# A change to a kernel

A Trainium2 kernel in Tile. Each change is traced through the code before it is run; then its result is given, and at the end why.

## The inputs

From the reference program:

~~~python
D_MODEL = 1024
BATCH = 1
SEQ = 512
DEPTH = 2
DEC_BATCH = 1
DEC_SEQ = 32
PAST_LEN = 1024
CHUNK = 64
Q_BLOCK = 128
GMLP_CHUNK = 128
D_A = D_MODEL // 4
N_A_HEADS = 4
A_HEAD = D_A // N_A_HEADS
D_B = D_MODEL // 2
N_B_HEADS = 8
V_DIM = D_B // N_B_HEADS
NOPE_DIM = 64
ROPE_DIM = 32
Q_LORA = 384
KV_LORA = 256
ROPE_THETA = 10000.0
ATTN_SCALE = (NOPE_DIM + ROPE_DIM) ** -0.5
D_C = D_MODEL // 4
N_C_BLOCKS = 4
C_HEAD = D_C // N_C_BLOCKS
LRU_CONV = 4
LRU_C = 8.0
D_MIX = D_A + D_B + D_C
IN_SPLITS = (D_A, D_A, Q_LORA, KV_LORA, ROPE_DIM, D_C, D_C)
D_IN = sum(IN_SPLITS)
D_FF = 2816
FFN_CONV = 3
ALPHA = (2.0 * DEPTH) ** 0.25
BETA = (8.0 * DEPTH) ** -0.25
LN_EPS = 1e-5
RMS_EPS = 1e-6
kernel_name = "hymba_style_gmlp_mla_rglru_streaming_step"
~~~

The reference program's inputs, by name, type and shape:

~~~text
x_prompt: float32 [1, 512, 1024]
x_sample: float32 [1, 32, 1024]
cache_kv_latent: float32 [2, 1, 1024, 256]
cache_k_rope: float32 [2, 1, 1024, 32]
state_lru_h: float32 [2, 1, 256]
state_lru_conv: float32 [2, 1, 3, 256]
state_ffn_conv: float32 [2, 1, 2, 5632]
ln1_g: float32 [2, 1024]
ln1_b: float32 [2, 1024]
ln2_g: float32 [2, 1024]
ln2_b: float32 [2, 1024]
w_in: float32 [2, 1024, 1696]
w_o: float32 [2, 1024, 1024]
gmlp_w_s: float32 [2, 4, 128, 128]
gmlp_b_s: float32 [2, 4, 128]
mla_q_norm_g: float32 [2, 384]
mla_w_uq: float32 [2, 384, 768]
mla_kv_norm_g: float32 [2, 256]
mla_w_uk: float32 [2, 256, 8, 64]
mla_w_uv: float32 [2, 256, 8, 64]
lru_conv_w: float32 [2, 4, 256]
lru_conv_b: float32 [2, 256]
lru_w_r: float32 [2, 4, 64, 64]
lru_b_r: float32 [2, 256]
lru_w_i: float32 [2, 4, 64, 64]
lru_b_i: float32 [2, 256]
lru_lam: float32 [2, 256]
ffn_w_up: float32 [2, 1024, 5632]
ffn_conv_w: float32 [2, 3, 5632]
ffn_conv_b: float32 [2, 5632]
ffn_w_down: float32 [2, 2816, 1024]
~~~

## The kernel

This version passes the check below. Parts that the changes do not touch are left out, as marked.

~~~python
from contextlib import ExitStack
import concourse.bass as bass
import concourse.tile as tile
from concourse import mybir
from concourse._compat import with_exitstack
F32 = mybir.dt.float32
F32R = mybir.dt.float32r
BF16 = mybir.dt.bfloat16
AF = mybir.ActivationFunctionType
ALU = mybir.AluOpType
AX = mybir.AxisListType
DEPTH = 2
D = 1024
SEQ = 512
DEC = 32
PAST = 1024
W = 548
HW = 274
S0 = 516
PG = 552
D_FF = 2816
# ... lines 22 to 25 left out
SCALE = 96 ** -0.5
# ... lines 27 to 33 left out
C_BS = 59
NVA = 63
C_NG1 = 63
C_NG2 = 71
F_W = 0
F_B = 132
F_ST = 176
NVF = 264
@with_exitstack
def trunk_kernel(ctx: ExitStack, tc: tile.TileContext, i, o, k):
    nc = tc.nc
# ... lines 45 to 51 stand in the diff
        return psum.tile([128, 512], F32, tag=tag, name=name, bufs={"ps": 5, "ss": 3}[tag])
    def const(shape, dt, name, bufs=1):
        return pool.tile(shape, dt, tag=name, name=name, bufs=bufs)
    def act(out, in_, func=AF.Copy, **kw):
        nc.scalar.activation(out=out, in_=in_, func=func, **kw)
    def tt(out, a, b, op, e=None):
        (e or nc.vector).tensor_tensor(out=out, in0=a, in1=b, op=op)
    def stt(out, a, s, b, op0, op1):
        nc.vector.scalar_tensor_tensor(out=out, in0=a, scalar=s, in1=b, op0=op0, op1=op1)
    def tsc(out, a, s1, s2, op0, op1=None, e=None):
        if op1 is None:
            (e or nc.vector).tensor_scalar(out=out, in0=a, scalar1=s1, scalar2=None, op0=op0)
        else:
            (e or nc.vector).tensor_scalar(out=out, in0=a, scalar1=s1, scalar2=s2, op0=op0, op1=op1)
    def split(hi, lo, src):
        act(hi, src)
        tt(lo, src, hi.bitcast(F32), ALU.subtract)
    def mm3(ps, lh, ll, rh, rl, start, stop):
        nc.tensor.matmul(ps, lh, rh, start=start, stop=False)
        nc.tensor.matmul(ps, lh, rl, start=False, stop=False)
        nc.tensor.matmul(ps, ll, rh, start=False, stop=stop)
    def load_w(src, kk, cols, name):
        wr = pool.tile([128, kk, cols], F32, tag="wr", name=name + "r", bufs=BUFS["wr"])
        nc.sync.dma_start(out=wr, in_=src)
        return wr
    def split_w(wr, kk, cols, name):
        wh = pool.tile([128, kk, cols], F32R, tag="wh", name=name + "h", bufs=BUFS["wh"])
        wl = pool.tile([128, kk, cols], F32R, tag="wl", name=name + "l", bufs=BUFS["wl"])
        split(wh, wl, wr)
        return wh, wl
    def weights(src, kk, cols, name):
        return split_w(load_w(src, kk, cols, name), kk, cols, name)
# ... lines 84 to 90 left out
    trim = const([128, 128], F32, "trim")
    nc.sync.dma_start(out=trim, in_=k["tri"])
    ropeq = const([128, 2, W], F32, "ropeq")
    nc.sync.dma_start(out=ropeq, in_=k["ropeq"])
    ropek = const([128, 2, 5, 32], F32, "ropek")
    nc.sync.dma_start(out=ropek, in_=k["ropek"])
    ones = const([128, 128], F32, "ones")
    nc.vector.memset(ones, 1.0)
    mrow = const([1, 128], BF16, "mrow")
    nc.vector.memset(mrow[:, 0:64], 1.0)
# ... lines 101 to 110 stand in the diff
    X = [[const([128, W], F32R, f"x{s}{m}") for m in range(8)] for s in ("h", "l")]
    XH, XL = X
    xd = [dram.tile([8, 128, W], F32, tag=f"xd{l}", name=f"xd{l}") for l in range(DEPTH)]
    def vec_stage(l):
        va = const([128, NVA + 16], F32, "va", 2)
        vf = const([128, NVF], F32, "vf", 1)
        kvg = const([128, 256], F32, "kvg", 1)
        nc.sync.dma_start(out=kvg, in_=i["mla_kv_norm_g"][l].rearrange("(o d) -> o d", o=1).to_broadcast([128, 256]))
        st = page("vst", tag="pp")
        ra = st[0:NVA, 0:128]
        r0 = 0
# ... lines 122 to 126 left out
        for nm in ("ln1_g", "ln1_b", "ln2_g", "ln2_b", "mla_q_norm_g"):
            put(i[nm][l].rearrange("(r p) -> r p", p=128))
        put(i["lru_conv_w"][l].rearrange("j (r p) -> (j r) p", p=128))
        for nm in ("lru_conv_b", "lru_b_r", "lru_b_i", "lru_lam"):
# ... lines 131 to 140 left out
        sp = const([128, 12], F32, "sp", 2)
# ... lines 142 to 147 left out
        nc.vector.reciprocal(out=sp[:, 6:8], in_=sp[:, 6:8])
# ... lines 149 to 157 left out
        st2 = page("vst2", tag="pp")
# ... lines 159 to 207 left out
    HV = (slice(0, HW), slice(HW, W))
    def col_weights(src, kk, name, kper=8):
        res = []
        for c in range(0, kk, kper):
            n = min(kper, kk - c)
            wh, wl = weights(src[128 * c:128 * (c + n)].rearrange("(k p) c -> p k c", p=128), n, 128, name)
            for j in range(n):
                res.append((wh, wl, j))
        return res
    def mms(ws, kts, hv, hook=None):
        bs = [bank("mm") for _ in ws]
        nk = len(kts)
        for j in range(nk):
            for b, w in zip(bs, ws):
                wh, wl, ci = w[j]
                rh, rl = kts[j]
                mm3(b[:, 0:HW], wh[:, ci, :], wl[:, ci, :], rh[:, HV[hv]], rl[:, HV[hv]], j == 0, j == nk - 1)
            if hook is not None and j == 2:
                hook()
        return [b[:, 0:HW] for b in bs]
# ... lines 228 to 236 stand in the diff
        sqs = [[page(f"sq{m}", tag="kb") for m in range(3)] for _ in range(2)]
        oc = const([128, 16], F32, "oc")
        def ev_xc(m, hv, ps):
            if hv == 0:
                act(xcb[m][:, 3:3 + HW], ps)
            else:
                act(xcb[m][:, 3 + HW:515], ps[:, 0:512 - HW])
                act(xcb[m][:, 518:550], ps[:, S0 - HW:HW])
        def ev_cq(m, hv, ps):
# ... lines 246 to 252 stand in the diff
        va, vf, kvg, sp4 = vecs[l] = vec_stage(l)
        for m in (1, 2):
            w = col_weights(win[:, 512 + 128 * m:640 + 128 * m], 8, f"wcq{m}")
            for hv in range(2):
# ... lines 257 to 263 stand in the diff
                nc.gpsimd.tensor_copy(out=x[:, 515 + j:516 + j], in_=va[:, C_CST + 2 * j + m:C_CST + 2 * j + m + 1])
            xc = page("xc", tag="pt")
            nc.gpsimd.memset(xc[:, 547:548], 0.0)
# ... lines 267 to 279 stand in the diff
            sq = [p[:, 0:HW] for p in sqs[hv]]
# ... lines 281 to 331 stand in the diff
            nc.vector.reciprocal(out=wq, in_=wq)
            act(r, r, AF.Sqrt, scale=4.0)
            tt(ig, ig, wq, ALU.mult)
            tt(ig, ig, r, ALU.mult)
            tsc(wq, wq, 2.0, -1.0, ALU.mult, ALU.add)
            hh = page("lh", tag="pt")
            nc.vector.tensor_tensor_scan(out=hh[:, 0:512], data0=wq[:, 0:512], data1=ig[:, 0:512], initial=0.0,
                                         op0=ALU.mult, op1=ALU.add)
# ... lines 340 to 346 left out
            tt(co[:, S0:W], hh[:, 515:547], co[:, S0:W], ALU.mult)
            cos_.append(co)
        for t in range(5):
            cs, n = tok(t)
            b = bank("kv")
            for j in range(8):
                wh, wl, ci = wkv[j]
                nc.tensor.matmul(b[0:n, 0:288], XH[j][:, cs], wh[:, ci, :], start=j == 0, stop=False)
# ... lines 355 to 363 stand in the diff
            act(junk[0:n, 0:256], b[0:n, 0:256], AF.Square, accum_out=sm[0:n, 0:1])
            tsc(sm[0:n, 1:2], sm[0:n, 0:1], 1.0 / 256, RMS_EPS, ALU.mult, ALU.add)
            rsqrt(sm[0:n, 2:3], sm[0:n, 1:2], sm[0:n, 3:4])
            stt(lat[0:n], b[0:n, 0:256], sm[0:n, 2:3], kvg[0:n], ALU.mult, ALU.mult)
            kr = krp[:, 96 * t:96 * t + 96]
            rt = const([128, 32], F32, "krt", 2)
            cosk, sink = ropek[0:n, 0, t, :], ropek[0:n, 1, t, :]
            nc.gpsimd.memset(kr[0:n, 0:64], 0.0)
            tt(kr[0:n, 64:96], b[0:n, 256:288], cosk, ALU.mult)
            tt(rt[0:n, 0:16], b[0:n, 272:288], sink[:, 0:16], ALU.mult)
            tt(rt[0:n, 16:32], b[0:n, 256:272], sink[:, 16:32], ALU.mult)
            tt(kr[0:n, 64:96], kr[0:n, 64:96], rt[0:n], ALU.add)
            if t < 4:
                nc.sync.dma_start(out=o[2][l, 0, 128 * t:128 * t + 128], in_=lat)
                nc.sync.dma_start(out=o[3][l, 0, 128 * t:128 * t + 128], in_=kr[:, 64:96])
            else:
# ... lines 380 to 387 stand in the diff
                for t in range(4):
                    transpose(b[:, 128 * t:128 * t + 128], lts[t][:, 128 * c:128 * c + 128])
                split(ckh[c][:, 0:512], ckl[c][:, 0:512], b)
# ... lines 391 to 482 stand in the diff
            gs = slice(128 * (pr % 2), 128 * (pr % 2) + 128)
            for hv in range(2):
# ... lines 485 to 543 stand in the diff
                for t in range(4):
                    c0 = 256 * (t % 2) + 128 * c
                    transpose(b[:, 128 * t:128 * t + 128], ga[t // 2][:, c0:c0 + 128])
                transpose(b2[:, 32 * c:32 * c + 32], ga[2][0:DEC, 128 * c:128 * c + 128])
                split(XH[c][:, 0:512], XL[c][:, 0:512], b)
                split(XH[c][:, S0:W], XL[c][:, S0:W], b2[:, 32 * c:32 * c + 32])
            b = bank("ocT")
            transpose(b[0:16, 0:128], oc)
            ocT = const([16, 128], F32, "ocT")
            act(ocT, b[0:16, 0:128])
            nc.sync.dma_start(out=o[4][l, 0].rearrange("(r p) -> r p", p=128), in_=ocT[0:2])
# ... lines 555 to 672 stand in the diff
            nc.vector.tensor_reduce(out=s[:, 3:4], in_=s[:, 0:3], axis=AX.X, op=ALU.max, negate=True)
            act(sp[g][0][:, 0:512], sp[g][0][:, 0:512], AF.Exp, bias=s[:, 3:4], accum_out=s[:, 5:6])
            act(sp[g][1][:, 0:544], sp[g][1][:, 0:544], AF.Exp, bias=s[:, 3:4], accum_out=s[:, 6:7])
            tt(s[:, 7:8], s[:, 5:6], s[:, 6:7], ALU.add)
# ... lines 677 to 721 stand in the diff
                split(XH[2 + pr][rs, S0:W], XL[2 + pr][rs, S0:W], b[rs, 64 * pr + 32 * j:64 * pr + 32 * j + 32])
    class LN:
        def __init__(self, xT, first_op, va, cg, cb, cng, spill, final):
            self.x, self.op, self.va, self.cg, self.cb, self.cng = xT, first_op, va, cg, cb, cng
            self.st = [None, None]
            self.spill = spill
            self.final = final
        def evac(self, m, hv, ps):
# ... lines 730 to 778 left out
        def stats(self, hv):
# ... lines 780 to 784 left out
            mu, v, rs, t = s, q, c, page("lnt", tag="kb")[:, 0:HW]
# ... lines 786 to 791 left out
        def apply(self, hv):
            va = self.va
            mu, rs, _ = self.st[hv]
# ... lines 795 to 812 left out
    def proj_ln(wsrc, kts, ln, name, kper, ns, pre):
# ... lines 814 to 821 left out
        for hv in range(2):
            ps = mms([w], kts, hv)[0]
# ... lines 824 to 834 left out
        for j in range(ns):
            ps = mms([ws[j]], kts, 1)[0]
# ... lines 837 to 840 left out
        def hook():
# ... lines 842 to 844 left out
    def wo_stage(l, va, pre):
# ... lines 846 to 855 left out
        nxt, hook = proj_ln(lambda m: i["w_o"][l, :, 128 * m:128 * m + 128], kts, ln, "wo", 8, 3, pre)
        return xT, nxt, hook
    def up_w(l, i_, s):
        c0 = D_FF * s + 128 * i_
        return col_weights(i["ffn_w_up"][l][:, c0:c0 + 128], 8, "wup", 8)
    def ffn(l, va, vf, xT, first, hook, pre):
# ... lines 862 to 865 left out
        for bl in range(NB):
# ... lines 867 to 898 left out
            if bl == 0:
                done = len(first)
                for hv in range(2):
                    ps = mms(first, KX, hv, hook if hv == 0 else None)
# ... lines 903 to 942 left out
        win = i["w_in"][l]
        return [col_weights(win[:, c:c + 128], 8, f"win{c}") for c in (1184, 1312, 512)]
    vecs = {}
    nxt, hook = [], None
# ... lines 947 to 949 left out
        va, vf, kvg, sp4 = vecs[l]
        xT, nxt, hook = wo_stage(l, va, lambda: [up_w(l, 0, 0), up_w(l, 0, 1), up_w(l, 1, 0)])
        nxt, hook = ffn(l, va, vf, xT, nxt, hook, (lambda: pre_in(l + 1)) if l + 1 < DEPTH else None)
# ... lines 953 to 977 left out
    ropeq = np.stack([np.tile(cos2.T, (4, 1)), np.tile(sin2.T, (4, 1))], 1) * f(SCALE)
    ropek = np.zeros((128, 2, 5, 32), f)
    for t in range(5):
        p0, n = (128 * t, 128) if t < 4 else (S0, DEC)
# ... lines 982 to 984 left out
    return dict(ident=np.eye(128, dtype=f), tri=tri, ropeq=np.ascontiguousarray(ropeq, f), ropek=ropek)
def kernel(**inputs):
# ... lines 987 to 1000 left out
    for n, shape in enumerate(_OUTS):
        outs.append(nc.dram_tensor(f"out_{n}_dram", shape, F32, kind="ExternalOutput").ap())
# ... lines 1003 to 1006 left out
~~~

## The check

Each version is built for the chip and then run in the instruction-level simulator with its race detector on. The run must end, and the outputs must be finite and agree with the reference within bounds. A version can fail by a data race, a semaphore race, a deadlock, NaN or inf, wrong values, a read of memory that it has not written, or a refusal by the build. The simulator fills memory that was never written with NaN and refuses most reads of bytes that still belong to an earlier tile. Tile gives a tile its slot at its first write; tiles of one tag take their slots in the order in which the code first writes them, while other ready work may be reordered; a deadlock over slots is found when the kernel is built.

## Change 1, to the kernel above

~~~diff
--- before.py
+++ after.py
@@ -45,7 +45,7 @@
     pool = ctx.enter_context(tc.tile_pool(name="sb", bufs=1))
     psum = ctx.enter_context(tc.tile_pool(name="ps", bufs=1, space=bass.MemoryType.PSUM))
     dram = ctx.enter_context(tc.tile_pool(name="dr", bufs=1, space=bass.MemoryType.DRAM))
-    BUFS = dict(pg=28, pt=12, kb=8, pp=6, wr=3, wh=5, wl=5)
+    BUFS = dict(pg=27, pt=12, kb=8, pp=6, cr=2, wr=3, wh=5, wl=5)
     def page(name, dt=F32, tag="pg"):
         return pool.tile([128, PG], dt, tag=tag, name=name, bufs=BUFS[tag])
     def bank(name, tag="ps"):
@@ -101,10 +101,9 @@
     nc.vector.memset(mrow[:, 64:128], 0.0)
     mcol = const([1, 64], BF16, "mcol")
     nc.vector.memset(mcol, -1e30)
-    QS = [const([128, 4, 64], F32R, f"QS{j}") for j in range(2)]
-    QR = [const([32, 8, 32], F32R, f"QR{j}") for j in range(2)]
-    for j in range(2):
-        nc.vector.memset(QS[j].bitcast(F32), 0.0)
+    QS = const([128, 4, 64], F32, "QS")
+    QR = const([32, 8, 32], F32, "QR")
+    nc.vector.memset(QS, 0.0)
     def transpose(out, in_):
         p = in_.shape[0]
         nc.tensor.transpose(out, in_, ident[0:p, 0:p])
@@ -228,9 +227,10 @@
     KX = [(XH[m], XL[m]) for m in range(8)]
     def tok(t):
         return (slice(128 * t, 128 * t + 128), 128) if t < 4 else (slice(S0, W), DEC)
+    def mm1(ps, a, b, start=True, stop=True):
+        nc.tensor.matmul(ps, a, b, start=start, stop=stop)
     def mixer(l, pre, hook):
         win = i["w_in"][l]
-        wx = pre
         xcb = [page(f"xcb{m}") for m in range(2)]
         gate = [page(f"gate{m}") for m in range(2)]
         cq = [page(f"cq{m}") for m in range(3)]
@@ -246,7 +246,7 @@
             act(cq[m][:, HV[hv]], ps)
             act(sqs[hv][m][:, 0:HW], ps, AF.Square)
         for hv in range(2):
-            ps = mms(wx, KX, hv, hook if hv == 0 else None)
+            ps = mms(pre, KX, hv, hook if hv == 0 else None)
             ev_xc(0, hv, ps[0])
             ev_xc(1, hv, ps[1])
             ev_cq(0, hv, ps[2])
@@ -257,7 +257,7 @@
                 ev_cq(m, hv, mms([w], KX, hv)[0])
         lru = []
         nc.vector.memset(oc, 0.0)
-        for m in range(2):
+        def lru_conv(m):
             x = xcb[m]
             nc.gpsimd.memset(x[:, 0:3], 0.0)
             for j in range(3):
@@ -267,13 +267,10 @@
             act(xc[:, 0:547], x[:, 0:547], AF.Identity, scale=va[:, C_CW + m:C_CW + m + 1], bias=va[:, C_CB + m:C_CB + m + 1])
             for j in range(1, 4):
                 stt(xc[:, 0:547], x[:, j:j + 547], va[:, C_CW + 2 * j + m:C_CW + 2 * j + m + 1], xc[:, 0:547], ALU.mult, ALU.add)
-            xh, xl = page("xch", F32R, "pt"), page("xcl", F32R, "pt")
-            split(xh[:, 0:W], xl[:, 0:W], xc[:, 0:W])
-            lru.append((xc, xh, xl))
-        for m in range(2):
-            w = col_weights(win[:, 1440 + 128 * m:1568 + 128 * m], 8, f"wga{m}")
-            for hv in range(2):
-                act(gate[m][:, HV[hv]], mms([w], KX, hv)[0], AF.Gelu_apprx_tanh)
+            for j in range(3):
+                nc.gpsimd.tensor_copy(out=oc[:, 4 + 2 * j + m:5 + 2 * j + m], in_=x[:, 512 + j:513 + j])
+                nc.gpsimd.tensor_copy(out=oc[:, 10 + 2 * j + m:11 + 2 * j + m], in_=x[:, 547 + j:548 + j])
+            lru.append(xc)
         cqh = [page(f"cqh{m}", F32R) for m in range(3)]
         cql = [page(f"cql{m}", F32R) for m in range(3)]
         def rms_a(hv):
@@ -281,51 +278,42 @@
             tt(sq[0], sq[0], sq[1], ALU.add)
             tt(sq[0], sq[0], sq[2], ALU.add)
             b = bank("rms")
-            nc.tensor.matmul(b[:, 0:HW], ones, sq[0], start=True, stop=True)
+            mm1(b[:, 0:HW], ones, sq[0])
             tsc(sq[1], b[:, 0:HW], 1.0 / 384, RMS_EPS, ALU.mult, ALU.add)
             rsqrt(sq[0], sq[1], sq[2])
             for m in range(3):
                 stt(cq[m][:, HV[hv]], cq[m][:, HV[hv]], va[:, C_QG + m:C_QG + m + 1], sq[0], ALU.mult, ALU.mult)
                 split(cqh[m][:, HV[hv]], cql[m][:, HV[hv]], cq[m][:, HV[hv]])
-        rms_a(0)
-        rms_a(1)
         wkv = []
         for c, n in ((0, 3), (3, 3), (6, 2)):
             wh, wl = weights(win[128 * c:128 * (c + n), 896:1184].rearrange("(k p) c -> p k c", p=128), n, 288, f"wkv{c}")
             wkv += [(wh, wl, j) for j in range(n)]
         ckh = [page(f"ckh{c}", F32R) for c in range(2)]
         ckl = [page(f"ckl{c}", F32R) for c in range(2)]
-        krh, krl = page("krh", F32R), page("krl", F32R)
+        krT = page("krT")
         lats = [page(f"lat{j}") for j in range(3)]
         lts = [lats[t // 2][:, 256 * (t % 2):256 * (t % 2) + 256] for t in range(5)]
         krs = []
-        krp = page("krp", tag="kb")
-        gw = []
+        krp = page("krp", tag="pp")
+        gw = page("gw", tag="pt")
+        gwv = gw[:, 0:512].rearrange("p (g m c) -> p g m c", g=2, m=2)
+        nc.gpsimd.memset(gw[:, 0:512], 0.0)
         for g, nm in enumerate(("lru_w_r", "lru_w_i")):
-            wr = pool.tile([128, 2, 128], F32, tag="wr", name=nm, bufs=BUFS["wr"])
-            nc.gpsimd.memset(wr, 0.0)
             for n in range(4):
                 r0 = 64 * (n % 2)
-                nc.sync.dma_start(out=wr[r0:r0 + 64, n // 2, r0:r0 + 64], in_=i[nm][l, n])
-            gw.append(split_w(wr, 2, 128, nm))
+                nc.sync.dma_start(out=gwv[r0:r0 + 64, g, n // 2, r0:r0 + 64], in_=i[nm][l, n])
         rgs = [[page("rg", tag="pt") for _ in range(2)] for _ in range(2)]
         def lru_gates(m):
-            xc, xh, xl = lru[m]
             for g in range(2):
                 for hv in range(2):
                     b = bank("gt")
-                    mm3(b[:, 0:HW], gw[g][0][:, m, :], gw[g][1][:, m, :], xh[:, HV[hv]], xl[:, HV[hv]], True, True)
+                    mm1(b[:, 0:HW], gwv[:, g, m, :], lru[m][:, HV[hv]])
                     cb = (C_BR, C_BI)[g] + m
                     act(rgs[m][g][:, HV[hv]], b[:, 0:HW], AF.Sigmoid, bias=va[:, cb:cb + 1])
         cos_ = []
         def lru_rest(m):
-            x = xcb[m]
-            xc = lru[m][0]
+            xc = lru[m]
             r, ig = rgs[m][0][:, 0:W], rgs[m][1][:, 0:W]
-            for j in range(3):
-                nc.gpsimd.tensor_copy(out=oc[:, 4 + 2 * j + m:5 + 2 * j + m], in_=x[:, 512 + j:513 + j])
-                nc.gpsimd.tensor_copy(out=oc[:, 10 + 2 * j + m:11 + 2 * j + m], in_=x[:, 547 + j:548 + j])
-            act(r, r, AF.Tanh, scale=sp4[:, m:m + 1])
             tt(ig, ig, xc[:, 0:W], ALU.mult)
             wq = page("lw", tag="pt")[:, 0:W]
             tsc(wq, r, 1.0, None, ALU.add)
@@ -355,9 +343,11 @@
                 nc.tensor.matmul(b[0:n, 0:288], XL[j][:, cs], wh[:, ci, :], start=False, stop=False)
                 nc.tensor.matmul(b[0:n, 0:288], XH[j][:, cs], wl[:, ci, :], start=False, stop=j == 7)
             if t == 0:
-                lru_gates(0)
-            if t == 2:
-                lru_gates(1)
+                rms_a(0)
+            if t == 1:
+                rms_a(1)
+            if t in (2, 3):
+                lru_conv(t - 2)
             lat = lts[t]
             junk = page("sqj", tag="pp")
             sm = const([128, 8], F32, "smk", 3)
@@ -380,8 +370,8 @@
                 nc.sync.dma_start(out=o[7][l, 0], in_=lat[0:n])
                 nc.sync.dma_start(out=o[8][l, 0], in_=kr[0:n, 64:96])
             krs.append(kr)
-        csT = const([128, 2, 96], F32R, "csT")
-        csn = const([DEC, 2, 256], F32R, "csn")
+        csT = const([128, 96], F32, "csT")
+        csn = const([DEC, 256], F32, "csn")
         def kv_post():
             for c in range(2):
                 b = bank("ckT")
@@ -391,92 +381,61 @@
             b = bank("krT")
             for t in range(4):
                 transpose(b[0:96, 128 * t:128 * t + 128], krs[t])
-            split(krh[64:96, 0:512], krl[64:96, 0:512], b[64:96])
+            act(krT[64:96, 0:512], b[64:96])
             b = bank("csT")
             for c in range(2):
                 transpose(b[:, 32 * c:32 * c + 32], lts[4][0:DEC, 128 * c:128 * c + 128])
             transpose(b[0:32, 64:96], krs[4][0:DEC, 64:96])
-            split(csT[:, 0, 0:64], csT[:, 1, 0:64], b[:, 0:64])
-            split(csT[0:32, 0, 64:96], csT[0:32, 1, 64:96], b[0:32, 64:96])
-            split(csn[:, 0], csn[:, 1], lts[4][0:DEC])
-        wsn = pool.tile([128, 4, 128], F32, tag="wr", name="wsn", bufs=BUFS["wr"])
-        nc.sync.dma_start(out=wsn, in_=i["gmlp_w_s"][l].rearrange("h i j -> i h j"))
-        wst = page("wst", tag="pp")
-        wsh, wsl = page("wsh", F32R, "kb"), page("wsl", F32R, "kb")
-        def ws_post():
-            b = bank("wsT")
-            for h in range(4):
-                transpose(b[:, 128 * h:128 * h + 128], wsn[:, h, :])
-            tt(wst[:, 0:512].rearrange("p (h c) -> p h c", h=4), b.rearrange("p (h c) -> p h c", h=4),
-               trim.rearrange("p (o c) -> p o c", o=1).to_broadcast([128, 4, 128]), ALU.mult)
-            split(wsh[:, 0:512], wsl[:, 0:512], wst[:, 0:512])
-        wuv = []
-        for c in range(4):
-            wh, wl = weights(win[256 * c:256 * c + 256, 0:512].rearrange("(k p) c -> p k c", p=128), 2, 512, f"wuv{c}")
-            wuv += [(wh, wl, 0), (wh, wl, 1)]
-        guv = []
-        vH = [page("vH", F32R, "kb") for _ in range(2)]
-        vL = [page("vL", F32R, "kb") for _ in range(2)]
-        vs = page("vs", F32R, "kb")
-        for t in range(5):
-            cs, n = tok(t)
-            b = bank("uv")
-            for j in range(8):
-                wh, wl, ci = wuv[j]
-                nc.tensor.matmul(b[0:n], XH[j][:, cs], wh[:, ci, :], start=j == 0, stop=False)
-                nc.tensor.matmul(b[0:n], XL[j][:, cs], wh[:, ci, :], start=False, stop=False)
-                nc.tensor.matmul(b[0:n], XH[j][:, cs], wl[:, ci, :], start=False, stop=j == 7)
-            g = page(f"guv{t}")
-            act(g[0:n, 0:512], b[0:n], AF.Gelu_apprx_tanh)
-            guv.append(g)
-            if t < 4:
-                cc = slice(256 * (t % 2), 256 * (t % 2) + 256)
-                split(vH[t // 2][:, cc], vL[t // 2][:, cc], g[:, 256:512])
-            else:
-                split(vs[0:DEC, 0:256], vs[0:DEC, 256:512], g[0:DEC, 256:512])
-                nc.sync.dma_start(out=o[9][l, 0], in_=g[0:DEC, 256:512])
-            if t == 0:
-                kv_post()
-                lru_rest(0)
-            if t == 1:
-                ws_post()
-            if t == 2:
-                lru_rest(1)
-        ukr = load_w(i["mla_w_uk"][l].rearrange("(c p) h d -> p c (h d)", p=128), 2, 512, "wuk")
-        ukTh = [page(f"ukTh{c}", F32R, "pt") for c in range(2)]
-        ukTl = [page(f"ukTl{c}", F32R, "pt") for c in range(2)]
-        for c in range(2):
-            b = bank("ukT")
-            for pr in range(4):
-                transpose(b[:, 128 * pr:128 * pr + 128], ukr[:, c, 128 * pr:128 * pr + 128])
-            split(ukTh[c][:, 0:512], ukTl[c][:, 0:512], b)
-        for m in range(2):
-            split(XH[6 + m], XL[6 + m], cos_[m][:, 0:W])
+            nc.gpsimd.tensor_copy(out=csn, in_=lts[4][0:DEC])
+            act(csT[:, 0:64], b[:, 0:64])
+            act(csT[0:32, 64:96], b[0:32, 64:96])
+        ukr, uvr = [[page(f"{nm}{c}") for c in range(2)] for nm in ("ukr", "uvr")]
+        for nm, tl in (("mla_w_uk", ukr), ("mla_w_uv", uvr)):
+            for c in range(2):
+                nc.sync.dma_start(out=tl[c][:, 0:512], in_=i[nm][l, 128 * c:128 * c + 128].rearrange("p h d -> p (h d)"))
         uqs = i["mla_w_uq"][l].rearrange("(k p) (h d) -> p k h d", p=128, h=8)
         def uq_chunk(h0, nh, d0, nd, name):
             wr = pool.tile([128, 3, 256], F32, tag="wr", name=name + "r", bufs=BUFS["wr"])
             for kk in range(3):
                 nc.sync.dma_start(out=wr[:, kk, :].rearrange("p (h d) -> p h d", h=nh), in_=uqs[:, kk, h0:h0 + nh, d0:d0 + nd])
             return split_w(wr, 3, 256, name)
-        qh = [page(f"qh{h}", F32R) for h in range(8)]
-        ql = [page(f"ql{h}", F32R) for h in range(8)]
         wrope = uq_chunk(0, 8, 64, 32, "wuqr")
+        for m in range(2):
+            w = col_weights(win[:, 1440 + 128 * m:1568 + 128 * m], 8, f"wga{m}")
+            for hv in range(2):
+                act(gate[m][:, HV[hv]], mms([w], KX, hv)[0], AF.Gelu_apprx_tanh)
+            if m == 0:
+                kv_post()
+                lru_gates(0)
+            else:
+                lru_gates(1)
+        for m in range(2):
+            r = rgs[m][0][:, 0:W]
+            act(r, r, AF.Tanh, scale=sp4[:, m:m + 1])
         wnope = [uq_chunk(4 * g, 4, 0, 64, f"wuqn{g}") for g in range(2)]
-        rhl = []
+        qT = [page(f"q{h}") for h in range(8)]
+        rq = []
         for g in range(2):
-            rh, rl = page("rqh", F32R, "pt"), page("rql", F32R, "pt")
+            r1 = page("rq", tag="pp")
             for hv in range(2):
                 b = bank("qr")
                 gs = slice(128 * g, 128 * g + 128)
                 for j in range(3):
                     mm3(b[:, 0:HW], wrope[0][:, j, gs], wrope[1][:, j, gs], cqh[j][:, HV[hv]], cql[j][:, HV[hv]], j == 0, j == 2)
-                sh, r1 = page("qsh", tag="pp"), page("qr1", tag="pp")
+                sh = page("qsh", tag="pp")
+                rr = r1[:, HV[hv]]
                 nc.vector.stream_shuffle(sh[:, 0:HW], b[:, 0:HW], [(x + 16) % 32 for x in range(32)])
-                tt(r1[:, 0:HW], b[:, 0:HW], ropeq[:, 0, HV[hv]], ALU.mult)
+                tt(rr, b[:, 0:HW], ropeq[:, 0, HV[hv]], ALU.mult)
                 tt(sh[:, 0:HW], sh[:, 0:HW], ropeq[:, 1, HV[hv]], ALU.mult)
-                tt(r1[:, 0:HW], r1[:, 0:HW], sh[:, 0:HW], ALU.add)
-                split(rh[:, HV[hv]], rl[:, HV[hv]], r1[:, 0:HW])
-            rhl.append((rh, rl))
+                tt(rr, rr, sh[:, 0:HW], ALU.add)
+            rq.append(r1)
+        def ukT_post():
+            for c in range(2):
+                b = bank("ukT")
+                for pr in range(4):
+                    transpose(b[:, 128 * pr:128 * pr + 128], ukr[c][:, 128 * pr:128 * pr + 128])
+                act(ukT[c][:, 0:512], b)
+        ukT = [page(f"ukT{c}", tag="pt") for c in range(2)]
         for pr in range(4):
             e, od = 2 * pr, 2 * pr + 1
             wn = wnope[pr // 2]
@@ -485,59 +444,156 @@
                 b = bank("qn")
                 for j in range(3):
                     mm3(b[:, 0:HW], wn[0][:, j, gs], wn[1][:, j, gs], cqh[j][:, HV[hv]], cql[j][:, HV[hv]], j == 0, j == 2)
-                act(qh[e][:, HV[hv]], b[:, 0:HW], scale=SCALE)
-                stt(ql[e][:, HV[hv]], b[:, 0:HW], SCALE, qh[e][:, HV[hv]].bitcast(F32), ALU.mult, ALU.subtract)
-            for j, q in enumerate((qh, ql)):
-                nc.gpsimd.tensor_copy(out=QS[j][0:64, pr, 0:32], in_=q[e][0:64, S0:W].bitcast(F32))
-                nc.gpsimd.tensor_copy(out=QS[j][64:128, pr, 32:64], in_=q[e][64:128, S0:W].bitcast(F32))
-                nc.sync.dma_start(out=q[od][0:64, 0:W].bitcast(F32), in_=q[e][64:128, 0:W].bitcast(F32))
-                r = rhl[pr // 2][j]
-                for h in (e, od):
-                    p0 = 32 * (h % 4)
-                    nc.sync.dma_start(out=q[h][64:96, 0:W].bitcast(F32), in_=r[p0:p0 + 32, 0:W].bitcast(F32))
-                    nc.sync.dma_start(out=QR[j][:, h, :].bitcast(F32), in_=r[p0:p0 + 32, S0:W].bitcast(F32))
-        ukh, ukl = split_w(ukr, 2, 512, "wuk")
-        uvh, uvl = weights(i["mla_w_uv"][l].rearrange("(c p) h d -> p c (h d)", p=128), 2, 512, "wuvv")
+                act(qT[e][:, HV[hv]], b[:, 0:HW], scale=SCALE)
+            nc.gpsimd.tensor_copy(out=QS[0:64, pr, 0:32], in_=qT[e][0:64, S0:W])
+            nc.gpsimd.tensor_copy(out=QS[64:128, pr, 32:64], in_=qT[e][64:128, S0:W])
+            nc.sync.dma_start(out=qT[od][0:64, 0:W], in_=qT[e][64:128, 0:W])
+            r = rq[pr // 2]
+            for h in (e, od):
+                p0 = 32 * (h % 4)
+                nc.sync.dma_start(out=qT[h][64:96, 0:W], in_=r[p0:p0 + 32, 0:W])
+                nc.sync.dma_start(out=QR[:, h, :], in_=r[p0:p0 + 32, S0:W])
+            if pr == 0:
+                ukT_post()
+        def wtile(nm, tag):
+            return pool.tile([128, 2, 512], F32R, tag=tag, name=nm, bufs=BUFS[tag])
+        ukh, ukl, uvh, uvl = wtile("ukh", "wh"), wtile("ukl", "wl"), wtile("uvh", "wh"), wtile("uvl", "wl")
+        for h_, l_, r_ in ((ukh, ukl, ukr), (uvh, uvl, uvr)):
+            for c in range(2):
+                split(h_[:, c, :], l_[:, c, :], r_[c][:, 0:512])
         def k_pair(pr):
-            kh = [page("kh", F32R, "kb") for _ in range(2)]
-            kl = [page("kl", F32R, "kb") for _ in range(2)]
+            kk = [page("k", tag="kb") for _ in range(2)]
             b = bank("kn")
             for c in range(2):
                 cs = slice(128 * pr, 128 * pr + 128)
                 mm3(b, ukh[:, c, cs], ukl[:, c, cs], ckh[c][:, 0:512], ckl[c][:, 0:512], c == 0, c == 1)
-            split(kh[0][:, 0:512], kl[0][:, 0:512], b)
-            for t_, r in ((kh, krh), (kl, krl)):
-                nc.sync.dma_start(out=t_[1][0:64, 0:512].bitcast(F32), in_=t_[0][64:128, 0:512].bitcast(F32))
-                for j in range(2):
-                    nc.sync.dma_start(out=t_[j][64:96, 0:512].bitcast(F32), in_=r[64:96, 0:512].bitcast(F32))
-            return kh, kl
-        ga = [page(f"ga{j}", tag="pt") for j in range(3)]
-        for h in range(4):
-            b = bank("gs")
-            wc = slice(128 * h, 128 * h + 128)
-            bs = va[:, C_BS + h:C_BS + h + 1]
-            for tp in range(2):
-                pv = b[:, 128 * tp:128 * tp + 128].rearrange("p (n d) -> p n d", n=2)
-                v3 = [v[tp][:, 0:512].rearrange("p (n d) -> p n d", n=2)[:, :, 64 * h:64 * h + 64] for v in (vH, vL)]
-                mm3(pv, wsh[:, wc], wsl[:, wc], v3[0], v3[1], True, True)
-                for t in range(2):
-                    c0 = 256 * t + 64 * h
-                    stt(ga[tp][:, c0:c0 + 64], pv[:, t, :], bs, guv[2 * tp + t][:, 64 * h:64 * h + 64], ALU.add, ALU.mult)
-            ps2 = b[0:DEC, 256:320]
-            mm3(ps2, wsh[0:DEC, 128 * h:128 * h + 32], wsl[0:DEC, 128 * h:128 * h + 32],
-                vs[0:DEC, 64 * h:64 * h + 64], vs[0:DEC, 256 + 64 * h:320 + 64 * h], True, True)
-            stt(ga[2][0:DEC, 64 * h:64 * h + 64], ps2, bs[0:DEC], guv[4][0:DEC, 64 * h:64 * h + 64], ALU.add, ALU.mult)
-        ps_s = sample_scores(l, ukTh, ukTl, csT)
-        vph = [pool.tile([128, 2, 512], F32R, tag="wh", name=f"vph{j}", bufs=BUFS["wh"]) for j in range(2)]
-        vpl = [pool.tile([128, 2, 512], F32R, tag="wl", name=f"vpl{j}", bufs=BUFS["wl"]) for j in range(2)]
-        for t in range(4):
+            act(kk[0][:, 0:512], b)
+            nc.sync.dma_start(out=kk[1][0:64, 0:512], in_=kk[0][64:128, 0:512])
+            for j in range(2):
+                nc.sync.dma_start(out=kk[j][64:96, 0:512], in_=krT[64:96, 0:512])
+            return kk
+        ks = {0: k_pair(0)}
+        vp = [page(f"vp{t}") for t in range(4)]
+        def v_tile(t):
             b = bank("vp")
             cs = slice(128 * t, 128 * t + 128)
             for c in range(2):
                 mm3(b, ckh[c][:, cs], ckl[c][:, cs], uvh[:, c, :], uvl[:, c, :], c == 0, c == 1)
-            split(vph[t // 2][:, t % 2, :], vpl[t // 2][:, t % 2, :], b)
-        ks = {0: k_pair(0)}
-        def gm_post():
+            nc.vector.tensor_copy(out=vp[t][:, 0:512], in_=b)
+        wst = page("wst", tag="kb")
+        wsp = page("wsn", tag="kb")
+        wsn = wsp[:, 0:512].rearrange("p (h j) -> p h j", h=4)
+        nc.sync.dma_start(out=wsn, in_=i["gmlp_w_s"][l].rearrange("h i j -> i h j"))
+        def ws_post():
+            b = bank("wsT")
+            for h in range(4):
+                transpose(b[:, 128 * h:128 * h + 128], wsn[:, h, :])
+            tt(wst[:, 0:512].rearrange("p (h c) -> p h c", h=4), b.rearrange("p (h c) -> p h c", h=4),
+               trim.rearrange("p (o c) -> p o c", o=1).to_broadcast([128, 4, 128]), ALU.mult)
+        ss = sample_scores(l, ukT, csT)
+        sp = next(ss)
+        def st1(h):
+            kk = ks[h // 2][h % 2]
+            pn = []
+            p01 = page("p01", tag="pp")
+            for qb in range(4):
+                n = 128 * qb + 128
+                b = bank("s", "ss")
+                cs = slice(128 * qb, 128 * qb + 128)
+                mm1(b[:, 0:n], qT[h][0:96, cs], kk[0:96, 0:n], True, False)
+                mm1(b[:, n - 64:n], mrow, mcol, False, True)
+                sm = const([128, 4], F32, "sma", 6)
+                nc.vector.tensor_reduce(out=sm[:, 0:1], in_=b[:, 0:n], axis=AX.X, op=ALU.max, negate=True)
+                p = (p01[:, 0:128], p01[:, 128:384])[qb] if qb < 2 else page("p", tag="pp")[:, 0:n]
+                act(p, b[:, 0:n], AF.Exp, bias=sm[:, 0:1], accum_out=sm[:, 2:3])
+                nc.vector.reciprocal(out=sm[:, 3:4], in_=sm[:, 2:3])
+                tsc(p, p, sm[:, 3:4], None, ALU.mult)
+                pn.append(p)
+            return pn
+        ovs = {}
+        def st2(h, pn):
+            pr, j = h // 2, h % 2
+            if j == 1:
+                ovs[pr] = bank("ov")
+            ov = ovs[pr]
+            pts = [page("pt0", tag="pt"), page("pt1", tag="pt"), page("pt2", tag="pt")]
+            pend = []
+            def pv(kt, ph):
+                if j == 1:
+                    mm1(ov[:, 128 * kt:512], vp[kt][:, 128 * pr:128 * pr + 128], ph, kt == 0, kt == 3)
+                else:
+                    mm1(ov[0:64, 128 * kt:512], vp[kt][:, 128 * pr:128 * pr + 64], ph, kt == 0, kt == 3)
+            for kt in range(4):
+                n = 512 - 128 * kt
+                b = bank("pT")
+                for qb in range(kt, 4):
+                    transpose(b[:, 128 * (qb - kt):128 * (qb - kt) + 128], pn[qb][:, 128 * kt:128 * kt + 128])
+                c0 = 256 if kt == 3 else 0
+                ph = pts[min(kt, 2)][:, c0:c0 + n]
+                act(ph, b[:, 0:n])
+                pend.append((kt, ph))
+                if kt >= 1:
+                    pv(*pend.pop(0))
+            yield
+            pv(*pend.pop(0))
+            if j == 0:
+                split(XH[2 + pr][:, 0:512], XL[2 + pr][:, 0:512], ov)
+        order = [1, 0, 3, 2, 5, 4, 7, 6]
+        pns = {}
+        wuv = []
+        for c in range(4):
+            wh, wl = weights(win[256 * c:256 * c + 256, 0:512].rearrange("(k p) c -> p k c", p=128), 2, 512, f"wuv{c}")
+            wuv += [(wh, wl, 0), (wh, wl, 1)]
+        guv = [page(f"guv{t}") for t in range(5)]
+        def uv_tile(t):
+            cs, n = tok(t)
+            b = bank("uv")
+            for j in range(8):
+                wh, wl, ci = wuv[j]
+                nc.tensor.matmul(b[0:n], XH[j][:, cs], wh[:, ci, :], start=j == 0, stop=False)
+                nc.tensor.matmul(b[0:n], XL[j][:, cs], wh[:, ci, :], start=False, stop=False)
+                nc.tensor.matmul(b[0:n], XH[j][:, cs], wl[:, ci, :], start=False, stop=j == 7)
+            act(guv[t][0:n, 0:512], b[0:n], AF.Gelu_apprx_tanh)
+            if t == 4:
+                nc.sync.dma_start(out=o[9][l, 0], in_=guv[4][0:DEC, 256:512])
+        uv_tile(0)
+        lru_rest(0)
+        lru_rest(1)
+        next(ss)
+        uv_tile(1)
+        next(ss)
+        v_tile(0)
+        v_tile(1)
+        uv_tile(2)
+        next(ss, None)
+        pns[1] = st1(1)
+        v_tile(2)
+        v_tile(3)
+        uv_tile(3)
+        ks[1] = k_pair(1)
+        pns[0] = st1(0)
+        uv_tile(4)
+        ws_post()
+        for m in range(2):
+            split(XH[6 + m], XL[6 + m], cos_[m][:, 0:W])
+        ga = [page(f"ga{j}", tag="pt") for j in range(3)]
+        def gmlp():
+            for h in range(4):
+                b = bank("gs")
+                wc = slice(128 * h, 128 * h + 128)
+                bs = va[:, C_BS + h:C_BS + h + 1]
+                hc = slice(64 * h, 64 * h + 64)
+                for t in range(4):
+                    pv = b[:, 64 * t:64 * t + 64]
+                    mm1(pv, wst[:, wc], guv[t][:, 256 + 64 * h:320 + 64 * h])
+                ps2 = b[0:DEC, 256:320]
+                mm1(ps2, wst[0:DEC, 128 * h:128 * h + 32], guv[4][0:DEC, 256 + 64 * h:320 + 64 * h])
+                for t in range(4):
+                    c0 = 256 * (t % 2) + 64 * h
+                    stt(ga[t // 2][:, c0:c0 + 64], b[:, 64 * t:64 * t + 64], bs, guv[t][:, hc], ALU.add, ALU.mult)
+                stt(ga[2][0:DEC, hc], ps2, bs[0:DEC], guv[4][0:DEC, hc], ALU.add, ALU.mult)
+                if h % 2:
+                    yield
             b2 = bank("gsT")
             for c in range(2):
                 b = bank("gaT")
@@ -555,118 +611,76 @@
             nc.sync.dma_start(out=o[10][l, 0].rearrange("(r p) -> r p", p=128), in_=ocT[2:4])
             nc.sync.dma_start(out=o[5][l, 0].rearrange("j (r p) -> (j r) p", p=128), in_=ocT[4:10])
             nc.sync.dma_start(out=o[11][l, 0].rearrange("j (r p) -> (j r) p", p=128), in_=ocT[10:16])
-        def st1(h):
-            kh, kl = ks[h // 2]
-            j = h % 2
-            pn = []
-            p01 = page("p01", tag="pp")
-            for qb in range(4):
-                n = 128 * qb + 128
-                b = bank("s", "ss")
-                cs = slice(128 * qb, 128 * qb + 128)
-                mm3(b[:, 0:n], qh[h][0:96, cs], ql[h][0:96, cs], kh[j][0:96, 0:n], kl[j][0:96, 0:n], True, False)
-                nc.tensor.matmul(b[:, n - 64:n], mrow, mcol, start=False, stop=True)
-                sm = const([128, 4], F32, "sma", 6)
-                nc.vector.tensor_reduce(out=sm[:, 0:1], in_=b[:, 0:n], axis=AX.X, op=ALU.max, negate=True)
-                p = (p01[:, 0:128], p01[:, 128:384])[qb] if qb < 2 else page("p", tag="pp")[:, 0:n]
-                act(p, b[:, 0:n], AF.Exp, bias=sm[:, 0:1], accum_out=sm[:, 2:3])
-                nc.vector.reciprocal(out=sm[:, 3:4], in_=sm[:, 2:3])
-                tsc(p, p, sm[:, 3:4], None, ALU.mult)
-                pn.append(p)
-            return pn
-        def st2(h, pn):
-            pr, j = h // 2, h % 2
-            ov = bank("ov")
-            pts = [(page("pth0", F32R, "pt"), page("ptl0", F32R, "pt")), (page("pth1", F32R, "pt"), page("ptl1", F32R, "pt")),
-                   (page("pth2", F32R, "pt"), page("ptl2", F32R, "pt"))]
-            pend = []
-            def pv(kt, ph, pl):
-                vc = slice(128 * pr, 128 * pr + 128)
-                mm3(ov[:, 128 * kt:512], vph[kt // 2][:, kt % 2, vc], vpl[kt // 2][:, kt % 2, vc], ph, pl, kt == 0, kt == 3)
-            for kt in range(4):
-                n = 512 - 128 * kt
-                b = bank("pT")
-                for qb in range(kt, 4):
-                    transpose(b[:, 128 * (qb - kt):128 * (qb - kt) + 128], pn[qb][:, 128 * kt:128 * kt + 128])
-                ph, pl = pts[min(kt, 2)]
-                c0 = 256 if kt == 3 else 0
-                split(ph[:, c0:c0 + n], pl[:, c0:c0 + n], b[:, 0:n])
-                pend.append((kt, ph[:, c0:c0 + n], pl[:, c0:c0 + n]))
-                if kt >= 1:
-                    pv(*pend.pop(0))
-            yield
-            pv(*pend.pop(0))
-            rs = slice(64 * j, 64 * j + 64)
-            split(XH[2 + pr][rs, 0:512], XL[2 + pr][rs, 0:512], ov[rs])
-        so = sample_out(l, ps_s, uvh, uvl, csn)
-        pns = {0: st1(0)}
+        gm = gmlp()
+        so = sample_out(l, sp, csn)
         tail = None
-        for h in range(8):
-            if h % 2 == 0 and h + 2 < 8:
-                ks[h // 2 + 1] = k_pair(h // 2 + 1)
-            if h + 1 < 8:
-                pns[h + 1] = st1(h + 1)
+        for n_, h in enumerate(order):
+            if n_ % 2 == 0 and n_ >= 2 and n_ + 2 < 8:
+                ks[n_ // 2 + 1] = k_pair(n_ // 2 + 1)
+            if n_ + 2 < 8:
+                pns[order[n_ + 2]] = st1(order[n_ + 2])
             if tail is not None:
                 next(tail, None)
             tail = st2(h, pns.pop(h))
             next(tail)
-            if h == 0:
-                gm_post()
-            if h >= 2:
+            if n_ < 3:
+                next(gm, None)
+            else:
                 next(so, None)
         next(tail, None)
         for _ in so:
             pass
-    def sample_scores(l, ukTh, ukTl, csT):
+    def cache_page(l, n):
+        r = page("cr", tag="cr")
+        rv = r[:, 0:512].rearrange("p (t c) -> p t c", t=2)
+        nc.sync.dma_start(out=rv, in_=i["cache_kv_latent"][l, 0, 256 * n:256 * n + 256].rearrange("(t p) c -> p t c", p=128))
+        return rv
+    def sample_scores(l, ukT, csT):
+        rk = page("crk", tag="kb")
+        rkv = rk[:, 0:256].rearrange("p (t c) -> p t c", t=8)
+        nc.sync.dma_start(out=rkv, in_=i["cache_k_rope"][l, 0].rearrange("(t p) c -> p t c", p=128))
+        sp = [[page(f"sp{g}{j}") for j in range(2)] for g in range(2)]
+        yield sp
         b = bank("ql")
         for c in range(2):
             for pr in range(4):
                 cs = slice(128 * pr, 128 * pr + 128)
-                mm3(b[:, 256 * c + 64 * pr:256 * c + 64 * pr + 64], ukTh[c][:, cs], ukTl[c][:, cs],
-                    QS[0][:, pr, :], QS[1][:, pr, :], True, True)
-        qlh, qll = page("qlh", F32R, "pt"), page("qll", F32R, "pt")
-        split(qlh[:, 0:512], qll[:, 0:512], b)
-        raw = []
+                mm1(b[:, 256 * c + 64 * pr:256 * c + 64 * pr + 64], ukT[c][:, cs], QS[:, pr, :])
+        ql = page("ql", tag="pt")
+        act(ql[:, 0:512], b)
+        sm = [const([128, 12], F32, "sms", 2) for _ in range(2)]
+        qr = [QR[:, 4 * g:4 * g + 4, :].rearrange("p h t -> p (h t)") for g in range(2)]
         for j in range(2):
-            r = pool.tile([128, 4, 256], F32, tag="wr", name=f"cr{j}", bufs=BUFS["wr"])
-            nc.sync.dma_start(out=r, in_=i["cache_kv_latent"][l, 0, 512 * j:512 * j + 512].rearrange("(t p) c -> p t c", p=128))
-            raw.append(r)
-        rk = pool.tile([128, 8, 32], F32, tag="wr", name="crk", bufs=BUFS["wr"])
-        nc.sync.dma_start(out=rk, in_=i["cache_k_rope"][l, 0].rearrange("(t p) c -> p t c", p=128))
-        sp = [[page(f"sp{g}{j}") for j in range(2)] for g in range(2)]
-        cT = [[None] * 2 for _ in range(2)]
-        kT = [None] * 2
-        sm = [const([128, 12], F32, "sms", 2) for _ in range(2)]
-        qr = [[QR[a][:, 4 * g:4 * g + 4, :].rearrange("p h t -> p (h t)") for a in range(2)] for g in range(2)]
-        for j in range(2):
+            cT = []
+            raw = [cache_page(l, 2 * j + t) for t in range(2)]
             for c in range(2):
                 b = bank("cT")
                 for t in range(4):
-                    transpose(b[:, 128 * t:128 * t + 128], raw[j][:, t, 128 * c:128 * c + 128])
-                ch, cl = page("cTh", F32R, "pt"), page("cTl", F32R, "pt")
-                split(ch[:, 0:512], cl[:, 0:512], b)
-                cT[j][c] = (ch, cl)
+                    transpose(b[:, 128 * t:128 * t + 128], raw[t // 2][:, t % 2, 128 * c:128 * c + 128])
+                ch = page("cT", tag="pt")
+                act(ch[:, 0:512], b)
+                cT.append(ch)
             b = bank("kT")
             for t in range(4):
-                transpose(b[0:32, 128 * t:128 * t + 128], rk[:, 4 * j + t, :])
-            ch, cl = page("kTh", F32R, "pt"), page("kTl", F32R, "pt")
-            split(ch[0:32, 0:512], cl[0:32, 0:512], b[0:32])
-            kT[j] = (ch, cl)
+                transpose(b[0:32, 128 * t:128 * t + 128], rkv[:, 4 * j + t, :])
+            kT = page("kT", tag="pt")
+            nc.vector.tensor_copy(out=kT[0:32, 0:512], in_=b[0:32])
             for g in range(2):
                 b = bank("sc")
                 for c in range(2):
                     cs = slice(256 * c + 128 * g, 256 * c + 128 * g + 128)
-                    mm3(b, qlh[:, cs], qll[:, cs], cT[j][c][0][:, 0:512], cT[j][c][1][:, 0:512], c == 0, False)
-                mm3(b, qr[g][0], qr[g][1], kT[j][0][0:32, 0:512], kT[j][1][0:32, 0:512], False, True)
+                    mm1(b, ql[:, cs], cT[c][:, 0:512], c == 0, False)
+                mm1(b, qr[g], kT[0:32, 0:512], False, True)
                 act(sp[g][j][:, 0:512], b)
                 nc.vector.tensor_reduce(out=sm[g][:, j:j + 1], in_=b, axis=AX.X, op=ALU.max)
+            yield
         b = bank("sc2")
         for g in range(2):
             pv = b[:, 64 * g:64 * g + 32]
             for c in range(2):
                 cs = slice(256 * c + 128 * g, 256 * c + 128 * g + 128)
-                mm3(pv, qlh[:, cs], qll[:, cs], csT[:, 0, 32 * c:32 * c + 32], csT[:, 1, 32 * c:32 * c + 32], c == 0, False)
-            mm3(pv, qr[g][0], qr[g][1], csT[0:32, 0, 64:96], csT[0:32, 1, 64:96], False, True)
+                mm1(pv, ql[:, cs], csT[:, 32 * c:32 * c + 32], c == 0, False)
+            mm1(pv, qr[g], csT[0:32, 64:96], False, True)
             s = sm[g]
             act(sp[g][1][:, 512:544], pv)
             nc.vector.tensor_reduce(out=s[:, 2:3], in_=pv, axis=AX.X, op=ALU.max)
@@ -677,45 +691,45 @@
             nc.vector.reciprocal(out=s[:, 8:9], in_=s[:, 7:8])
             tsc(sp[g][0][:, 0:512], sp[g][0][:, 0:512], s[:, 8:9], None, ALU.mult)
             tsc(sp[g][1][:, 0:544], sp[g][1][:, 0:544], s[:, 8:9], None, ALU.mult)
-        return sp
-    def sample_out(l, sp, uvh, uvl, csn):
+    def sample_out(l, sp, csn):
         ol = None
         for j in range(2):
-            ch, cl = weights(i["cache_kv_latent"][l, 0, 512 * j:512 * j + 512].rearrange("(t p) c -> p t c", p=128), 4, 256, f"cn{j}")
             for t2 in range(2):
+                cn = cache_page(l, 2 * j + t2)
                 b = bank("spT")
                 for t in range(2):
                     for g in range(2):
                         c0 = 256 * t + 128 * g
                         k0 = 128 * (2 * t2 + t)
                         transpose(b[:, c0:c0 + 128], sp[g][j][:, k0:k0 + 128])
-                ph, pl = page("sph", F32R), page("spl", F32R)
-                split(ph[:, 0:512], pl[:, 0:512], b)
+                ph = page("sph", tag="kb")
+                act(ph[:, 0:512], b)
                 yield
                 if ol is None:
                     ol = bank("ol")
                 for t in range(2):
                     for c in range(2):
-                        mm3(ol[:, 256 * c:256 * c + 256], ch[:, 2 * t2 + t, 128 * c:128 * c + 128], cl[:, 2 * t2 + t, 128 * c:128 * c + 128],
-                            ph[:, 256 * t:256 * t + 256], pl[:, 256 * t:256 * t + 256], j == 0 and t2 == 0 and t == 0 and c == 0, False)
+                        mm1(ol[:, 256 * c:256 * c + 256], cn[:, t, 128 * c:128 * c + 128],
+                            ph[:, 256 * t:256 * t + 256], j == 0 and t2 == 0 and t == 0 and c == 0, False)
         b = bank("spT2")
         for g in range(2):
             transpose(b[0:32, 128 * g:128 * g + 128], sp[g][1][:, 512:544])
-        ph, pl = page("sph", F32R), page("spl", F32R)
-        split(ph[0:32, 0:256], pl[0:32, 0:256], b[0:32, 0:256])
+        ph = page("sph", tag="kb")
+        act(ph[0:32, 0:256], b[0:32, 0:256])
         yield
-        oh, olo = page("olh", F32R), page("oll", F32R)
         for c in range(2):
-            mm3(ol[:, 256 * c:256 * c + 256], csn[:, 0, 128 * c:128 * c + 128], csn[:, 1, 128 * c:128 * c + 128],
-                ph[0:32, 0:256], pl[0:32, 0:256], False, c == 1)
-        split(oh[:, 0:512], olo[:, 0:512], ol)
+            mm1(ol[:, 256 * c:256 * c + 256], csn[0:DEC, 128 * c:128 * c + 128], ph[0:32, 0:256], False, c == 1)
+        oh = page("olh", tag="kb")
+        act(oh[:, 0:512], ol)
         yield
+        uvr = [page(f"uvs{c}", tag="cr") for c in range(2)]
+        for c in range(2):
+            nc.sync.dma_start(out=uvr[c][:, 0:512], in_=i["mla_w_uv"][l, 128 * c:128 * c + 128].rearrange("p h d -> p (h d)"))
         b = bank("so")
         for pr in range(4):
             for c in range(2):
                 cs = slice(128 * pr, 128 * pr + 128)
-                os = slice(256 * c + 64 * pr, 256 * c + 64 * pr + 64)
-                mm3(b[:, 64 * pr:64 * pr + 64], uvh[:, c, cs], uvl[:, c, cs], oh[:, os], olo[:, os], c == 0, c == 1)
+                mm1(b[:, 64 * pr:64 * pr + 64], uvr[c][:, cs], oh[:, 256 * c + 64 * pr:256 * c + 64 * pr + 64], c == 0, c == 1)
         for pr in range(4):
             for j in range(2):
                 rs = slice(64 * j, 64 * j + 64)
~~~

### Trace

1. Hunks in order.
- BUFS: pg 28→27, new tag cr=2.
- QS, QR become single F32 tiles.
- mm1 added; `lru_conv` becomes a function called inside the kv loop at t=2,3 and writes `oc`.
- `krp` moves to pp; `gw` is one pt page; `krT`, `csT`, `csn` become F32.
- rms_a moves into the kv loop.
- `ukr`, `uvr` (4 pg pages) loaded early; gate matmuls, kv_post and lru_gates follow.
- `qT` (8 pg), `rq` (2 pp), `ukT` (pt), `ukh/ukl/uvh/uvl` in wh/wl.
- k_pair, `wst`, `wsp`, `rk`, `sph`, `olh` in kb; `vp`, `guv`, `sp` in pg.
- st2 shares `ov` over a head pair; new head order; gmlp, sample_scores become generators; cache_page in cr.

2. Space. pg loses a page of 552×4 = 2208 B and cr adds two; QS, QR and csn halve. Growth is near zero, so no sum is needed.

3. Is pg=27 enough? First writes in order, with last readers:
- xcb 2 (lru_conv), cq 3 (rms_a), cqh/cql 6 (qn matmuls), lats 3 (kv_post), ukr 2, uvr 2, gate[0], ckh/ckl 4, krT 1, gate[1]. xcb and cq release in the kv loop, lats after kv_post.
- At the qT writes: cqh/cql 6 + ukr/uvr 4 + gate 2 + ck 4 + krT 1 + qT 8 = 25.
- After the qn matmuls and splits: gate 2 + ck 4 + krT 1 + qT 8 = 15. `co` is set in lines left out; if it is new pages, up to 2 more.
- sp 4, vp 4, guv 5 add 13, giving 28 with gates. If `co` is a new page, the gate readers sit in lru_rest's omitted lines and gates release there. With `co` as two new pg pages, the sum is 13+2+13 = 28 at guv4, less qT[1], whose last reader st1(1) precedes uv_tile(3). That gives at most 27, and qT[0] also frees before uv_tile(4). Pages carried over from the previous layer are not shown.

4. Is wh/wl=5 enough? ukh is read by k_pair up to k_pair(3), called at n_=4. uvh is read by v_tile(0..3). Then `for c in range(4): wh, wl = weights(... f"wuv{c}")` writes four more wh tiles. That makes ukh, uvh, wuv0..3 = 6 tiles against `wh=5`. wnope's tiles release after the qn matmuls, so five slots go to ukh, uvh, wuv0, wuv1, wuv2.

5. wuv3's wh needs one of these five released.
- wuv0..2 are read by uv_tile(0..4), each of which also reads wuv3 at j=6,7, so they cannot finish without it.
- ukh stays until k_pair(3). That needs kb slots and ps banks written later in code order.
- uvh releases once v_tile(0..3) have run. In the code these come after uv_tile(0), but ready work may be reordered, so the question is whether the v_tiles can run first.

6. Each v_tile takes `b = bank("vp")`, tag "ps". Tiles of one tag are first written in code order. After wuv: the uv0 bank, ql bank, uv1 bank, the cT/kT/sc banks, vp0, vp1, uv2, more cT/kT/sc banks, sc2, vp2, vp3.
- The first write of uv0 is j=0 with wuv0, which is available. The tile then holds its bank until j=6,7, which need wuv3, and the Gelu evacuation.
- uv1 and uv2 likewise. That holds 3 of the 5 ps banks before vp3.
- Two banks remain for the rest. Each of those groups (ql, cT, kT, sc, sc2, vp) uses one bank and is evacuated, so PSUM alone does not close a cycle.

7. The SBUF side of those groups. `vp[t]` are pg pages, in first-write order: guv0 (uv_tile(0)'s `act(guv[t][0:n, 0:512], ...)`), sp pages, guv1, vp0, vp1, guv2, vp2, vp3. `guv[0]` is first written before `vp[0]` in the code, and both carry tag pg. So `nc.vector.tensor_copy(out=vp[t][:, 0:512], in_=b)` cannot precede the guv0 write.

8. Does uvh's release need the vp copy? uvh is released after the v_tile matmuls, not the copies. The matmuls need four ps banks. Banks vp0 and vp1 cannot be evacuated until guv0 is written. With uv0, uv1 held, then vp0 and vp1 held, four banks are taken. uv2's first write takes the fifth. In fact it blocks earlier: the "sc" banks are evacuated by `act(sp[g][j][:, 0:512], b)`, first writes of pg pages sp00, sp10 that follow guv0 in code order. So uv0, uv1, sc(g=0), sc(g=1) hold four banks, vp0 takes the fifth and cannot be evacuated, and vp1 gets no bank.

9. The cycle: wuv3's wh write waits for uvh's release; that waits for v_tile(1..3) matmuls; these wait for a ps bank; the five banks wait for pg first writes ordered behind guv0; guv0 waits for uv_tile(0) j=6,7, which read wuv3. ukh cannot break it: k_pair(1)'s "kn" bank comes after vp3 in ps order. In the passing code wuv was consumed before ukh and uvh were split, so those six tiles never coexisted. The wl tag has the same count: ukl, uvl and four wl tiles against `wl=5`. This is a slot deadlock on every schedule.

10. Shapes: all six tiles are [128,2,512], and each takes a slot; `split(h_[:, c, :], ...)` writes ukh and uvh before `weights(...)` in the code, which fixes their place ahead of wuv0.

11. Remaining places. pp=6: krp releases after kv_post. rq 2 + qsh is small. st1 takes p01 + 2 pages = 3; pns[1] and pns[0] hold 6. At n_=0 `st1(order[2])` asks for three more before st2(1) in the code. st2(1) needs ps banks and pt pages, not pp, so reordering may free them; it comes after step 9 in any case.

12. st2's `ov`: head 1 (j==1) runs first, with start at kt=0 over 128 partitions. Head 0 then starts with kt=0 on `ov[0:64, 0:512]`. The Trainium skill, page "PSUM — Partial Sum Buffer", states that the first-matmul flag clears bits, not data, only in the quadrants written. Partitions 64..127 keep head 1's result, so the split reads valid data.

13. New reads. `gwv` is zeroed by `memset(gw[:, 0:512], 0.0)` before the block DMAs. `qT[od]` rows 0:96 are written by two DMAs and read as `[0:96]`. `kk[1]` the same. `csn` is copied by GpSimd SBUF to SBUF, which is legal. `oc` is zeroed before lru_conv's copies. mm1 operands are both F32, as in the rms matmul; the bf16 mask matmul joins an fp32 group as it earlier joined an F32R one, closed by its own stop flag.

14. Weighing. The wh/wl over-subscription of steps 4 to 9 is certain, rests on printed lines, and is met at build time, before any simulated read or value. The pp pressure is possible only and later. The forecast is a deadlock over slots, reported when the kernel is built.

Verdict before the run: it deadlocks (chance of passing: 4 in 100).

### Result

The version deadlocked.

~~~text
DeadlockException: Deadlock detected!
Tile oc_7748 (needed by I-8153, InstMemset from kernel.py::259) is waiting for a slot of tag 'oc' (without tag= or offset=, a tile's tag is its name) of pool 'sb' (bufs=1); all of that tag's slots are held by oc_286.
Tile wuv3h_1416 (needed by I-1418, InstActivation from kernel.py::56) is waiting for a slot of tag 'wh' of pool 'sb' (bufs=5); all of that tag's slots are held by ukh_1358, uvh_1360, wuv0h_1398, wuv1h_1404, wuv2h_1410.
Tile wo2r_2576 (needed by I-2577, InstDMACopy from kernel.py::75) is waiting for a slot of tag 'wr' of pool 'sb' (bufs=3); all of that tag's slots are held by wo0r_2456, wo1r_2514, wuv3r_1414.
Tile cr_2320 (needed by I-2321, InstDMACopy from kernel.py::636) is waiting for a slot of tag 'cr' (without tag= or offset=, a tile's tag is its name) of pool 'sb' (bufs=2); all of that tag's slots are held by cr_2157, cr_2247.
Tile sc_1590 (needed by I-1591, InstMatmult from kernel.py::231) is waiting for a slot of tag 'ps' of pool 'ps' (bufs=5); all of that tag's slots are held by sc_1521, sc_1527, sc_1584, uv_1425, uv_1533.
If the tiles on a line above must be live at the same time, raise bufs= for their tag or give some of them another tag.
  line 1017, in kernel: with _tile.TileContext(nc) as tc:
~~~

## Trying a fix

Steps 4 to 9 found it: wuv3h_1416 waits on tag wh, whose five slots hold ukh, uvh and wuv0h to wuv2h, while the ps line shows two uv and three sc banks. The last uvh readers, v_tile(0..3), must precede the wuv loads, leaving ukh plus four.

~~~diff
--- before.py
+++ after.py
@@ -481,4 +481,6 @@
                 mm3(b, ckh[c][:, cs], ckl[c][:, cs], uvh[:, c, :], uvl[:, c, :], c == 0, c == 1)
             nc.vector.tensor_copy(out=vp[t][:, 0:512], in_=b)
+        for t in range(4):
+            v_tile(t)
         wst = page("wst", tag="kb")
         wsp = page("wsn", tag="kb")
@@ -563,11 +565,7 @@
         uv_tile(1)
         next(ss)
-        v_tile(0)
-        v_tile(1)
         uv_tile(2)
         next(ss, None)
         pns[1] = st1(1)
-        v_tile(2)
-        v_tile(3)
         uv_tile(3)
         ks[1] = k_pair(1)
~~~

In code order uvh and uvl are released before wuv3, so wh and wl peak at five with no added space. The vp pages come earlier, but the pg peak stays about 26 of 27, counting two likely co pages. The pp tag asks for nine pages at st1(3), yet st2(1) needs no pp page and can run first. A tolerance or a left-out allocation is the remaining risk. Chance of passing: 77 in 100.

The patched version passed the check.

The run confirms that moving the four `v_tile` calls suffices, with wh=5, wl=5 and pp=6 kept; the patched version was not run on a chip. It cures the fault, and the same move mends `wl`. It gives up the interleaving of `v_tile` with `uv_tile`. "must precede the wuv loads" is too strong: preceding `wuv3`'s split would do. By the first-write order, so would calls after all four loads but ahead of `uv_tile(0)`, since neither their banks nor their `vp` pages would then come behind it. The pg peak rests on a guess at left-out lines for `co`; the pass shows only that 27 pages suffice, not what the peak is.

## Why change 1 failed

A slot is taken at the first write, in code order within a tag, and held until the tile's last use, read or write; the check states the order, and the message shows the held slots.

Before the change all five `uv` tiles ran ahead of `split_w(ukr, 2, 512, "wuk")`, so the `wuv` tiles had been read before the `uk` and `uv` weights were split. After it, `wuv3h` waits for the slot of `uvh`, and the `v_tile` calls that read `uvh` need `ps` banks that come after `sc_1590`. That tile waits on five held banks: two `uv` banks, which need `wuv3h` to finish, and three `sc` banks. Each `sc` bank must be copied into an `sp` page whose first write comes after that of `guv[0]`, and `guv[0]` is written only when `uv_tile(0)` has read `wuv3h`.

On a chip. The build stops while the instructions are being ordered, so no program exists and nothing reaches a chip.

The trace in hindsight. Step 4 decided it. Steps 6 and 8 misorder `ps`, and step 7 misorders pg: only two `sp` pages precede `guv[1]`, and the other two follow it. Step 6 is also wrong that each later group is evacuated; the `sc` banks are not, as step 8 notes. The first `next(ss)` after `uv_tile(0)` runs ql and all of j=0, so two `sc` banks precede uv1; the second runs j=1 before `v_tile(0)`. "vp0 takes the fifth" is false: a third `sc` bank holds it, a fourth waits, and no vp bank is taken. "uv2's first write takes the fifth" is false likewise. Step 9 carries the slip on: `uvh` waits for all four `v_tile` calls, not "v_tile(1..3)", and "the five banks wait for pg first writes" is false of the two `uv` banks, which wait for `wuv3h`. Step 11's doubt about pp is closed by the patched version, which passes with pp=6: `st2(1)` takes no new pp slot, and it reads and frees the pages of `pns[1]`. Step 3 rested on left-out lines for `co`; the message names no pg wait.

To carry over. When a reordering moves the first writes or the last readers of tiles that share a tag, count the tiles live at each first write against `bufs`. For each possible release, follow its last reader through the first-write order of the other tags it needs, running each `next()` of a generator to its `yield`.
